# A change to a kernel

A Trainium2 kernel in raw Bass. Each change is traced through the code before it is run; then its result is given, and at the end why.

## The inputs

From the reference program:

~~~python
D_MODEL = 1024
BATCH = 1
SEQ = 512
DEPTH = 1
SB_HEADS = 8
SB_HEAD_DIM = 64
SB_WIDTH = SB_HEADS * SB_HEAD_DIM
SB_BLOCK = 128
POOL_WINDOWS = (2, 4, 8, 16)
POOL_GROUPS = 4
POOL_GROUP_DIM = 64
POOL_WIDTH = POOL_GROUPS * POOL_GROUP_DIM
GM_GROUPS = 4
GM_GROUP_DIM = 64
GM_WIDTH = GM_GROUPS * GM_GROUP_DIM
GM_CHUNK = 128
N_BRANCH = 3
D_FF = 4 * D_MODEL
RMS_EPS = 1e-6
IN_SIZES = (SB_WIDTH, SB_WIDTH, SB_WIDTH, POOL_WIDTH, GM_WIDTH, GM_WIDTH, N_BRANCH * D_MODEL)
D_IN = sum(IN_SIZES)
IN_SPLITS = tuple(int(s) for s in np.cumsum(IN_SIZES)[:-1])
GRID_W = 64
CTX_LEN = 256
N_MOD = 6
DIFF_HEADS = 4
DIFF_DH = 64
DIFF_VD = 2 * DIFF_DH
ATTN_WIDTH = DIFF_HEADS * DIFF_VD
HY_WIDTH = D_MODEL - ATTN_WIDTH
HY_ORDER = 2
HY_DIRS = 2
HY_EMB_DIM = 33
HY_BANDS = (HY_EMB_DIM - 1) // 2
HY_FILTER_ORDER = 64
HY_DECAY_TARGET = 1e-2
HY_FAST_DECAY_PCT = 0.3
HY_SLOW_DECAY_PCT = 1.5
Q_COLS = DIFF_HEADS * 2 * DIFF_DH
K_COLS = Q_COLS
V_COLS = ATTN_WIDTH
D_FF_2 = 2816
def setup_inputs(seed=0):
    out = dict(first_inputs(seed))
    for name, value in second_inputs(seed + 1).items():
        if name != "x":
            out[name + "_2"] = value
    return out
def setup_inputs(seed=0):
    import zlib
    import numpy as np
    out = dict(_drawn_inputs(seed))
    spreads = {}
    factors = {'gm_gain': 4.725,
     'b_spatial': 3.06,
     'ctx_2': 5.292,
     'c_ctx_2': 3.176,
     'b_mod_2': 7.126,
     'norm_mix_2': 8.0,
     'norm_ffn_2': 8.0,
     'lam_q1_2': 64.0,
     'lam_k1_2': 8.0,
     'lam_q2_2': 23.056,
     'lam_k2_2': 8.0,
     'subln_2': 40.313,
     'hy_conv_b_2': 43.025,
     'hy_b1_2': 3.642,
     'hy_b2_2': 2.741,
     'hy_freq_2': 8.0,
     'hy_norm_2': 39.978,
     'ffn_conv_b_2': 44.365,
     'final_norm_2': 2.799}
    for name, (base, spread) in spreads.items():
        noise = np.random.default_rng([zlib.crc32(name.encode()), seed]).standard_normal(out[name].shape)
        drawn = base * np.exp(spread * noise) if base else spread * noise
        out[name] = __import__('jax').numpy.asarray(drawn.astype(out[name].dtype))
    for name, factor in factors.items():
        out[name] = (out[name] * factor).astype(out[name].dtype)
    return out
~~~

## The kernel

This version passes the check below. Parts that the changes do not touch are left out, as marked.

~~~python
import numpy as np
import concourse.bass as bass
from concourse import mybir
from concourse.alu_op_type import AluOpType as ALU
from contextlib import ExitStack
F32 = mybir.dt.float32
F32R = mybir.dt.float32r
ACT = mybir.ActivationFunctionType
P = 128
S = 512
D = 1024
CHUNK = 2048
UNIT = 1024
SLOTS = 4
RAWS = 4
# ... lines 16 to 23 left out
def plan():
    out = []
    def pack(blocks, kind="w"):
        cur, n = [], 0
        for b in blocks:
            cur.append(b)
            n += b[3]
            if n == CHUNK:
                out.append((kind, cur))
                cur, n = [], 0
        if cur:
            out.append((kind, cur))
    def colmajor(name, c0, nm, kt=8):
        return [(name, k * P, c0 + m * P, P) for m in range(nm) for k in range(kt)]
    def wide(name, c0, n, ks, w=512):
        return [(name, k * P, c0 + j * w, w) for j in range(n) for k in ks]
    pack(colmajor("w_in", 1536, 4))
    pack(wide("w_in", 2048, 1, range(8), 256))
    pack(colmajor("w_in", 0, 8))
    pack(wide("w_in", 1024, 1, range(8)))
# ... lines 44 to 59 left out
    def with_spectrum(name, ks, order):
        pack(wide(name, 0, 2, ks))
        out.extend(("taps", [((order, e, k), 0, 0, 512) for k in range(4)]) for e in range(2))
    with_spectrum("w_out", range(8), 0)
    for hf in range(2):
# ... lines 65 to 71 left out
        if hf == 0:
            pack(wide("w_ff_out", 0, 2, range(16)))
            for i, ms in ((1, heavy), (4, heavy), (7, heavy), (9, light), (12, heavy)):
                out.insert(n0 + i, mod(ms.pop(0)))
        else:
            with_spectrum("w_ff_out", range(16, 32), 1)
# ... lines 78 to 81 left out
    pack(wide("w_in_2", 1024, 1, range(8)))
# ... lines 83 to 93 left out
    pack(wide("w_out_2", 0, 2, range(8)))
    for a, n in ((0, 12), (12, 10)):
        for m in range(a, a + n):
            pack([("ffn_w_up_2", k * P, o + m * P, P) for o in (0, 2816) for k in range(8)])
        pack(wide("ffn_w_down_2", 0, 2, range(a, a + n)))
# ... lines 99 to 133 left out
LOADS = list(RAW_AT)
# ... lines 135 to 138 left out
KT = range(8)
def unit(name, r, c, occ=0):
    return AT[name, r, c][occ][0]
class Waits:
    def __init__(self, engine, signal):
        self.engine, self.find, self.past = engine, signal, {}
    def wait_ge(self, name, n):
        s, before = self.find(name)
        if n > 0 and self.past.get(s.name, 0) < before + n:
            self.past[s.name] = before + n
            self.engine.wait_ge(s, before + n)
SHARED = {"sq": (("n1", 4), ("gm", 4), ("o", 8), ("nc", 2), ("nf", 8), ("s2", 16), ("n5", 4), ("o2", 8), ("dn", 9)),
          "sx": (("n2", 4), ("n3", 4)),
          "r": (("n1", 4), ("gm", 1), ("n2", 4), ("nc", 1), ("n3", 4), ("n5", 1)),
# ... lines 153 to 159 stand in the diff
          "zv": (("n3", 4), ("n4", 8)),
# ... lines 161 to 167 stand in the diff
          "p_score": (("p_sc", 24), ("p_ds", 16)),
          "p_weight": (("p_lk", 24), ("p_dt", 16)),
          "p_value": (("p_val", 24), ("p_dv", 16)),
          "p_narrow": (("p_ff", 32), ("p_up", 44)),
          "p_wide": (("p_o", 8), ("p_fo", 16), ("p_o2", 8), ("p_dn", 17)),
          "p_subn": (("p_sn", 4),),
          "high": (("qk_hi", 8), ("mx_hi", 4), ("ot_hi", 4), ("ef_hi", 4), ("g_hi", 12), ("ff_hi", 32), ("qk2_hi", 8),
                   ("ys_hi", 16), ("ug_hi", 22)),
          "low": (("qk_lo", 8), ("mx_lo", 4), ("ot_lo", 4), ("g_lo", 12), ("qk2_lo", 8)),
          "v_side": (("f_red", 21), ("tap_mul", 16), ("pg_pool", 4), ("gm_nv", 4), ("mx_z", 2)),
          "v_gate": (("eg_raw", 6), ("eg_mul", 4), ("ef_v", 8), ("g_mul", 18)),
# ... lines 179 to 182 left out
          "v_wide": (("o_y", 8), ("fo_y", 16), ("o2_v", 8), ("dn_v", 17)),
# ... lines 184 to 186 left out
          "a_first": (("proj_ev", 4), ("gmv_ev", 4), ("v_ev", 4), ("fo_c", 8)),
# ... lines 188 to 196 left out
BEFORE_IT.update({n: (kind, sum(k for _, k in names[:i]))
                  for kind, names in CHAINS.items() for i, (n, _) in enumerate(names)})
# ... lines 199 to 213 left out
def program(nc, a):
    ctx = ExitStack()
    with ctx:
        base = (nc.sbuf_base + 63) // 64 * 64
        names, sems, BANK = {}, {}, {}
        def at(name, kb, shape, dt=F32):
            names[name] = names.get(name, 0) + 1
            return nc.alloc_sbuf_tensor_at(f"{name}_{names[name]}", shape, dt, offset=base + int(kb * 1024))
        def signal(name):
            name, before = BEFORE_IT.get(name, (name, 0))
            if name not in sems:
                sems[name] = ctx.enter_context(nc.semaphore("s_" + name))
            return sems[name], before
        def sem(name):
            return signal(name)[0]
# ... lines 229 to 231 left out
        SPL = [at("spl", k, [P, 1280], F32R) for k in (10, 168)]
        WT = [at("wt", 3 * i, [P, 6, P]) for i in range(2)]
        HTh, HTl = at("HTh", 16, [P, 8, S], F32R), at("HTl", 32, [P, 8, S], F32R)
        TAB = [[at("tab", k, [P, 2, UNIT], F32R) for k in ks] for ks in ((128, 136), (32, 96))]
        RAW = [at("raw", 48 + 4 * i, [P, UNIT]) for i in range(RAWS)]
        WH = [at("wh", 64 + 4 * i, [P, UNIT], F32R) for i in range(SLOTS)]
        WL = [at("wl", 80 + 4 * i, [P, UNIT], F32R) for i in range(SLOTS)]
        FFh, FFl = at("FFh", 96, [P, 16, S], F32R), at("FFl", 128, [P, 16, S], F32R)
        QKh, QKl = at("QKh", 96, [P, 8, S], F32R), at("QKl", 112, [P, 8, S], F32R)
        MTh, MTl = QKh, QKl
        DELT, DEC = at("delt", 128, [P, CHUNK]), at("dec", 144, [P, CHUNK])
# ... lines 243 to 248 stand in the diff
        O2h, O2l = at("O2h", 128, [P, 4, S], F32R), at("O2l", 144, [P, 4, S], F32R)
        XO, SQO = at("xo", 136, [P, 4, S]), at("sqo", 128, [P, P])
        V2 = at("V2", 152, [P, 6, S])
        CS = at("cs", 152, [P, 2, S])
        EM = [[at("em", 164 + 3 * (2 * i + j), [P, 768]) for j in range(2)] for i in range(2)]
        U = at("U", 96, [P, 4, 1536])
        KF = [at("kf", 120 + 4 * i, [P, 2, S]) for i in range(2)]
        EDh, EDl = at("EDh", 152, [P, 4, S], F32R), at("EDl", 160, [P, 4, S], F32R)
        YS = [(at("ysh", k, [P, 2, S], F32R), at("ysl", k + 4, [P, 2, S], F32R)) for k in (0, 8, 168)]
        O3h, O3l = at("O3h", 152, [P, 4, S], F32R), at("O3l", 160, [P, 4, S], F32R)
        XN3, XN4 = at("xn3", 168, [P, 4, S]), at("xn4", 96, [P, 4, D])
# ... lines 260 to 271 left out
        SRT = at("smallring", 206.75, [P, 128])
        WPT = at("wpool", 207.25, [P, 2, 64])
        RD = at("rd", 207.25, [P, 32])
        PS = ctx.enter_context(nc.psum_tensor("PS", [P, 8, S], F32))
# ... lines 276 to 283 left out
        NF, N3, NC = SRT[:, 72:96], SRT[:, 0:16], SRT[:, 16:24]
        ND = [SRT[:, 96 + 8 * i:104 + 8 * i] for i in range(4)]
        N4, NL, N5 = SRT[:, 24:48], SRT[:, 48:72], SRT[:, 72:88]
        def T(k, n=S):
# ... lines 288 to 304 left out
        TAIL = {"w_out": unit("w_out", 0, S), "w_ff_out": unit("w_ff_out", 24 * P, S), "w_out_2": unit("w_out_2", 0, S),
# ... lines 306 to 346 left out
        def FO_OUT(hf, n, i):
            return 4 * n + i + 1 if hf == 0 else 8 + 2 * i + 1 if n else i + 1
        def tensor_program(engine):
# ... lines 350 to 354 left out
            turns = [tuple(range(8))]
            def bank(key, s, n, among=None):
                among = among or turns[0]
                i = place.get(among, -1) + 1
                place[among] = i
                b = among[i % len(among)]
                if drained[b] is not None:
                    e.wait_ge(drained[b][0], drained[b][1])
                drained[b] = (s, n)
                BANK[key] = b
                return b
# ... lines 366 to 375 left out
            def tp(out, in_):
                return nc.tensor.transpose(out, in_, IDENT)
            def weights(name, r, c, occ=0):
                u, o, n = AT[name, r, c][occ]
                if u != at_unit[0]:
                    assert u == at_unit[0] + 1
                    at_unit[0] = u
                    fresh[0] = u > 0
                    s, n_low = lows(u)
                    e.wait_ge(s, n_low)
                k = u % SLOTS
                return WH[k][:, o:o + n], WL[k][:, o:o + n]
# ... lines 388 to 404 left out
            def rehearse(n):
                for _ in range(n):
                    tp(PS[:, 7, 3 * P:4 * P], IDENT)
            e.wait_ge("ident", 1)
            rehearse(36)
            for i in range(4):
# ... lines 411 to 413 left out
                for k in KT:
                    if i == 0:
                        bank(("n1", k), "n1_lo", k + 1, tuple(range(8)))
                    m = tp(PS[:, BANK["n1", k], i * P:(i + 1) * P], Y[:, i, k * P:(k + 1) * P])
                    if i == 3:
                        m.then_inc(sem("p_n1"), 1)
            RING6, RING2 = tuple(range(6)), (6, 7)
            def first_group(key, s, n, c, done):
                b = bank(key, s, n, RING6)
# ... lines 423 to 433 left out
            def feature_group(key, s, n, c, ready, done):
                b = bank(key, s, n, RING6)
                for k in KT:
# ... lines 437 to 446 left out
            def first(k):
# ... lines 448 to 451 left out
                elif k < 12:
                    if k == 4:
                        for i in range(4):
                            bank(("gmv", i), "gmv_ev", i + 1, RING6)
                        for kk in KT:
# ... lines 457 to 459 left out
                else:
                    if k == 12:
                        for i in range(4):
                            bank(("v", i), "v_ev", V_TURN.index(i) + 1, RING6)
                    token_step("v", k - 12, 1024, S, "p_v", V_TURN)
            def filter_layer(l):
                b = bank(("filt", l), "f_red", 7 * l + 1, RING2)
# ... lines 467 to 473 left out
            def taps(i, o):
                n = 4 * i + 2 * o
                for d in range(2):
                    bank(("tap", n + d), "tap_mul", n + d + 1, RING2)
# ... lines 478 to 483 left out
            def mix(q):
                b = bank(("mix", q), *(("mx_lo", q + 1) if q < 2 else ("mx_z", q - 1)), RING2)
# ... lines 486 to 508 left out
            def scores(p):
                h, ss = SB[2 * p]
                c = h // 2
                for i in range(2):
                    bank(("z", 2 * p + i), "sb_e2", 2 * p + i + 1, ZB)
# ... lines 514 to 536 left out
            def values(p):
                h, ss = SB[2 * p]
                if ss[0] == 3:
                    bank(("o", h // 2), "ot_lo", h // 2 + 1, OB)
# ... lines 541 to 550 left out
            def early(f):
                g, part = divmod(f, 4)
                if part == 0:
                    bank(("eg", g), "eg_raw", g + 1, RING2)
# ... lines 555 to 577 left out
            for q in range(4):
                b = bank(("eb", q), "eg_mul", q + 1)
# ... lines 580 to 584 left out
            for m in range(EARLY):
                b = bank(("ef", m), "ef_v", 4 * m + 1)
# ... lines 587 to 590 left out
            for m in range(EARLY, 8):
                q = m - EARLY
                for g in range(3):
                    b = bank(("gate", q, g), "g_sig", 3 * q + g + 1)
                    for k in KT:
                        i = mm3(PS[:, b, :], weights("w_in", k * P, 2304 + g * D + m * P), HT(k), k == 0, k == 7)
                    i.then_inc(sem("p_gate"), 1)
                for g, (name, ks, o) in enumerate((("w_br_sb", 4, 0), ("w_br_pool", 2, 4), ("w_br_gm", 2, 6))):
                    b = bank(("branch", q, g), "g_mul", 3 * q + g + 1)
# ... lines 600 to 602 left out
            def wide(n, key, s, count, name, ks, x, done, ready=None, between=None):
                bs = [bank((key, 4 * n + i), s, count(i)) for i in range(4)]
                for j, k in enumerate(ks):
                    if between:
                        between(j)
                    wk = weights(name, k * P, n * S)
                    if ready:
                        e.wait_ge(*ready(j))
                    h, l = x(j)
                    for i in range(4):
                        m = mm3(PS[:, bs[i], :], (h[:, i * P:(i + 1) * P], l[:, i * P:(i + 1) * P]), wk, j == 0,
                                j == len(ks) - 1)
                        if j == len(ks) - 1:
                            m.then_inc(sem(done), 1)
            def rows(n, key, s, count, name, ks, x, done, ready=None, among=None, between=None, split=False):
# ... lines 618 to 620 left out
                def step(i, j, wk, part=0):
                    if j == 0:
                        bs.append(bank((key, 4 * n + i + part), s, count(i + part), among))
# ... lines 624 to 638 left out
                for i in range(4):
                    for part in parts(i):
                        for j in range(head, last + 1):
# ... lines 642 to 645 left out
                            if between:
                                between(i, j)
# ... lines 648 to 650 left out
            for n, half_of in ((0, wide), (1, rows)):
                half_of(n, "out", "o_sq", lambda i: 4 * n + i + 1, "w_out", KT, lambda k: tile(MTh, MTl, k), "p_o", mt_ready)
            def spectrum(o, part):
# ... lines 654 to 657 left out
                else:
                    among = tuple(BANK["out" if o == 0 else ("fo", 1), i] for i in range(1, 5))
                for k in range(4):
                    w = weights((o, part, k), 0, 0)
                    for f in range(2):
                        if k == 0:
                            bank(("spec", q, f, 0), "sp_d", 8 * o + 4 * part + 2 * f + 2, among)
                            bank(("spec", q, f, 1), "sp_q", 4 * o + 2 * part + f + 1, among)
# ... lines 666 to 670 left out
            def first_part(o):
                return tuple(BANK["spec", 2 * o, f, k] for f in range(2) for k in range(2))
            def others(o):
                return tuple(x for x in range(8) if x not in first_part(o))
# ... lines 675 to 678 left out
            def turn(key, kd, xn, ready, s, done, among=tuple(range(8))):
                for k in range(kd):
                    b = bank((key, k), *s(k), among)
                    for i in range(4):
                        e.wait_ge(ready, i + 1)
                        r = tp(PS[:, b, i * P:(i + 1) * P], xn[:, i, k * P:(k + 1) * P])
                    r.then_inc(sem(done), 1)
            spectrum(0, 0)
            turn("n2", 8, Y, "n2_xn", split_out("n2"), "p_n2", others(0))
            spectrum(0, 1)
            def FF(k):
                return tile(FFh, FFl, k)
            for hf in range(2):
                for m in range(16):
                    b = bank(("ff", hf, m), "ff_sq", 16 * hf + m + 1,
                             others(0) if hf == 0 and m < 4 else None)
                    for k in KT:
                        if hf == 0 and m == 0:
# ... lines 697 to 720 stand in the diff
            for m in range(4):
                b = bank(("q2", m), "rp_cp", m + 1, others(1) if m < 2 else None)
                for k in KT:
                    e.wait_ge(*LOW_DONE("n3", k))
                    i = mm3(PS[:, b, :], weights("w_in_2", k * P, m * P), HT(k), k == 0, k == 7)
                i.then_inc(sem("p_q2"), 1)
            for m in range(4):
                b0, b1 = bank(("kc", m), "kc_lo", m + 1), bank(("kx", m), "rp_cp", 4 + m + 1)
                for k in KT:
                    e.wait_ge("nc_lp", 2)
                    w = weights("w_in_2", k * P, S + m * P)
# ... lines 732 to 736 left out
            bs = [bank(("v2", i), *V2_READY(i)) for i in range(6)]
# ... lines 738 to 771 left out
            def diff_turn(n):
# ... lines 773 to 775 left out
                for k in range(6):
                    i = tp(flat[:, k * P:(k + 1) * P], EM[n % 2][0][:, k * P:(k + 1) * P])
# ... lines 778 to 788 left out
            def hyena_part(j, part):
                if part == 0:
                    bank(("hy", j), "hc_v", 6 * j + 6, RING2)
# ... lines 792 to 799 left out
            def hyena_group(j):
                bank(("hy", j), "hc_v", 6 * j + 6, GROUP_AT[j])
                for k in KT:
                    i = mm3(PS[:, BANK["hy", j], :], weights("w_in_2", k * P, 1536 + j * P), HT(k), k == 0, k == 7)
                i.then_inc(sem("p_hy"), 1)
            def hyena_turn(j):
                b = bank(("ht", j), *(("fu_v", 2 * j + 2) if j < 4 else ("u_ev", j - 3)), HT_AT.get(j, RING4))
                e.wait_ge("hc_v", 6 * j + 6)
                for i in range(4):
                    r = tp(PS[:, b, i * P:(i + 1) * P], T(HSLOT(j))[:, i * P:(i + 1) * P])
                r.then_inc(sem("p_ht"), 1)
            def sub_turn(h):
                b = bank(("sn", h), "o2_lo", h + 1, RING4)
                e.wait_ge("sn_x", 4 * h + 4)
                for i in range(4):
                    r = tp(PS[:, b, i * P:(i + 1) * P], XO[:, i, h * P:(h + 1) * P])
# ... lines 816 to 833 left out
            def first_forward():
                b = [bank(("fw", 0, c), "pr_v", 4, RING4) for c in range(2)]
# ... lines 836 to 849 left out
            def forward(o, f):
                n = 4 * o + f
                for c in range(2):
                    b = bank(("fw", n, c), "pr_v", 6 * n + 4, (6,) if (n, c) == (5, 1) else RING4)
# ... lines 854 to 858 left out
            def backward(o, f):
                n = 4 * o + f
                y = n % 3
                for c in range(2):
                    e.wait_ge("ys_lo", 2 * n + c + 1)
                    for q in range(2):
                        if f == 0:
                            a = 2 * c + q
                            bank(("acc", o, a), *(("ac_q", 2 * o + a - 1) if a > 1 else ("ac_v", 4 * o + 2 * a + 2)),
# ... lines 868 to 911 left out
            banks0 = [bank(("o2", i), "o2_v", i + 1, RING4) for i in range(4)]
            wide2(0, banks0, [(O2, c) for c in range(4)])
            turn("n5", 4, XN3, "n5_xn", split_out("n5"), "p_n5", ACC)
            wide2(0, banks0, [(O3, c) for c in range(4, 8)])
            def turn_n4(hf, tiles):
                for k in KT:
                    if k % 2 == 0 and tiles[0] == 2 * hf:
                        bank(("n4", hf, k // 2), *Z_HALF(k + 1, hf), RING4 if hf == 0 else tuple(BANK["o2", 4 + i] for i in range(4)))
                    for i in tiles:
                        e.wait_ge("n4_xn", i + 1)
                        c = 256 * (k % 2) + P * (i % 2)
                        m = tp(PS[:, BANK["n4", hf, k // 2], c:c + P], XN4[:, i, k * P:(k + 1) * P])
                    if k % 2 and tiles[-1] == 2 * hf + 1:
                        m.then_inc(sem("p_n4"), 1)
            rows(1, "o2", "o2_v", lambda i: 4 + i + 1, "w_out_2", KT, lambda c: tile(*(O2 if c < 4 else O3), c % 4), "p_o2",
                 among=tuple(BANK["n5", k] for k in range(4)), between=lambda i, j: turn_n4(0, (0, 1)) if (i, j) == (3, 1) else None)
            FIRST = [(m, q) for m in range(2) for q in range(2)]
            for m, q in FIRST:
                bank(("up", m, q), "uc_v", 7 * m + 6 + q, RING4)
            def up_early(m, q):
                c, out = HALF(0), PS[:, BANK["up", m, q], HALF(0)]
                for k in KT:
# ... lines 934 to 937 left out
                for k in KT:
# ... lines 939 to 946 left out
            for m, q in FIRST:
                c = HALF(1)
                for k in KT:
# ... lines 950 to 953 left out
            early_banks = tuple(BANK["up", m, q] for m, q in FIRST)
            turns[0] = tuple(x for x in range(8) if x not in early_banks) + early_banks
            for first_m, count in ((0, 12), (12, 10)):
                for m in range(first_m, first_m + count):
                    for q in range(2 if m > 1 else 0):
                        b = bank(("up", m, q), "uc_v", 7 * m + (6 if q == 0 else 7))
                        for k in KT:
                            i = mm3(PS[:, b, :], weights("ffn_w_up_2", k * P, 2816 * q + m * P), HT(k), k == 0, k == 7)
                        i.then_inc(sem("p_up"), 1)
                for n in range(2):
# ... lines 964 to 968 left out
                    else:
                        wide(*down)
        def scalar_program(engine):
# ... lines 972 to 974 left out
            def weights(upto):
                while done[0] <= min(upto, NU - 1):
                    u = done[0]
                    if u not in PRE:
                        i, n = RAW_AT["unit", u, 0], UNITS[u][2]
                        e.wait_ge(f"d_raw{i % RAWS}", 16 * (i // RAWS + 1))
                        if u >= SLOTS:
                            e.wait_ge("w_used", u - SLOTS + 1)
                        act(WH[u % SLOTS][:, :n], RAW[i % RAWS][:, :n], ACT.Copy).then_inc(sem("w_hi"), 1)
                    done[0] += 1
# ... lines 985 to 996 left out
            for k in KT:
                if k == 4:
                    weights(1)
                e.wait_ge("p_n1", k + 1)
                act(HTh[:, k, :], PS[:, BANK["n1", k], :], ACT.Copy, scale=pp("g_mix_pre", k)).then_inc(sem("n1_hi"), 1)
            def take_values(ts):
                for t in ts:
# ... lines 1004 to 1174 left out
            for k in KT:
                if k == 2:
                    weights(u + 2 * SLOTS - 1)
                e.wait_ge("p_n2", k + 1)
                act(HTh[:, k, :], PS[:, BANK["n2", k], :], ACT.Copy, scale=pp("g_ff_pre", k)).then_inc(sem("n2_hi"), 1)
            weights(unit((0, 1, 3), 0, 0) + SLOTS - 1)
            for hf in range(2):
                for m in range(16):
# ... lines 1183 to 1187 left out
                        e.wait_ge(f"d_kd{q}", 16)
                    act(T(q % 2), PS[:, BANK["ff", hf, m], :], ACT.Relu).then_inc(sem("ff_relu"), 1)
                    e.wait_ge("ff_sq", q + 1)
                    if hf:
                        e.wait_ge("p_fo", 8)
                    act(FFh[:, m, :], T(2 + q % 2), ACT.Copy).then_inc(sem("ff_hi"), 1)
                    if q == 0:
                        take_spectrum(0, 1)
                    if q == 28:
                        e.wait_ge("d_ct", 16)
                        for i in range(2):
# ... lines 1199 to 1204 stand in the diff
                    e.wait_ge("nf_sq", q - 1)
                    act(T(q % 2), half(Y, i, n), ACT.Square,
                        accum_out=NF[:, 2 * i + n:2 * i + n + 1]).then_inc(sem("nf_sq"), 1)
                if hf == 0:
                    for n in range(2):
                        weights(unit("w_ff_out", 15 * P, n * S) + SLOTS - 1)
                        for i in range(4):
                            e.wait_ge("p_fo", 4 * n + i + 1)
                            act(half(Y, i, n), PS[:, BANK[("fo", 0), 4 * n + i], :], ACT.Copy).then_inc(sem("fo_c"), 1)
            e.wait_ge("ax", 2)
# ... lines 1215 to 1222 stand in the diff
                square_fo(i, 0)
            u = TAIL["w_ff_out"]
            weights(u + SLOTS - 1)
            for i in range(0, 8, 4):
                e.wait_ge("w_used", u)
                act(HCh[:, i:i + 4, :], ZC[:, i:i + 4, :], ACT.Copy).then_inc(sem("nc_hi"), 1)
            for i in range(4):
                square_fo(i, 1)
                root(NF[:, 16 + i:17 + i], NF[:, 8 + i:9 + i], D, "nf_v", 2 * i + 1).then_inc(sem("nf_rt"), 1)
                if i >= 2:
                    weights(u + SLOTS + 2 * (i - 2))
# ... lines 1234 to 1239 left out
            def shifted(key, kd, w, slots, gain, shift, dh):
# ... lines 1241 to 1243 left out
                for k in range(kd):
                    if k % 2:
# ... lines 1246 to 1248 left out
                        act(T(slots[k % len(slots)], w), PS[:, BANK[key, k], :w], ACT.Identity, scale=gain[:, k:k + 1],
# ... lines 1250 to 1256 left out
            shifted("n3", 8, S, (5, 6, 7, 4), AX, MOD[:, 0:8], HTh)
# ... lines 1258 to 1286 left out
            for k in KT:
# ... lines 1288 to 1317 left out
            def conv_center(j):
# ... lines 1319 to 1322 left out
                act(T(HSLOT(j)), PS[:, BANK["hy", j], :], ACT.Identity, scale=pp("hy_conv_w_2", 12 + j),
# ... lines 1324 to 1424 left out
            for k in range(4):
                e.wait_ge("p_n5", k + 1)
                act(O3h[:, k, :], PS[:, BANK["n5", k], :], ACT.Copy, scale=pp("hy_norm_2", k)).then_inc(sem("n5_hi"), 1)
# ... lines 1428 to 1433 left out
            def shifted_half(hf):
# ... lines 1435 to 1438 left out
                for k in KT:
                    if k % 4 > 1:
                        e.wait_ge("p_n4", 4 * hf + k // 2 + 1)
                        if k >= 4:
                            e.wait_ge(*LOW_HALF(k - 4, hf))
                        act(T(4 + k % 4)[:, c], PS[:, BANK["n4", hf, k // 2], HALF(k % 2)], ACT.Identity,
# ... lines 1445 to 1466 left out
            for first_m, count in ((0, 12), (12, 10)):
                for m in range(first_m, first_m + count):
# ... lines 1469 to 1472 left out
                    act(z, PS[:, BANK["up", m, 0], :], ACT.Identity, scale=pp("ffn_conv_w_2", 22 + m),
# ... lines 1474 to 1504 left out
        def vector_program(engine):
            e = Waits(engine, signal)
            tt, ts, stt = nc.vector.tensor_tensor, nc.vector.tensor_scalar, nc.vector.scalar_tensor_tensor
# ... lines 1508 to 1522 left out
            def weights(upto):
                while low[0] <= min(upto, NU - 1):
                    u = low[0]
                    begun = summed[0] < len(MODS) and MODS[summed[0]][2] == u
                    if begun:
                        modulation(summed[0], 0)
                    if u not in POOL_LOW and u not in PRE:
                        n, k = UNITS[u][2], u % SLOTS
                        e.wait_ge("w_hi", highs(u))
                        tt(WL[k][:, :n], RAW[RAW_AT["unit", u, 0] % RAWS][:, :n], f32(WH[k][:, :n]),
                           ALU.subtract).then_inc(sem("lo_dve"), 1)
                    if begun:
                        modulation(summed[0], 1)
                        summed[0] += 1
                    low[0] += 1
            for i in range(4):
# ... lines 1539 to 1541 left out
                ts(Y[:, i, :], X[:, i, :], N1[:, 12 + i:13 + i], None, ALU.mult).then_inc(sem("n1_xn"), 1)
            e.wait_ge("d_c", 16)
            for k in KT:
                e.wait_ge("n1_hi", k + 1)
                stt(HTl[:, k, :], PS[:, BANK["n1", k], :], pp("g_mix_pre", k), f32(HTh[:, k, :]), ALU.mult,
# ... lines 1547 to 1563 left out
            def filter_layer(l):
# ... lines 1565 to 1567 left out
                ts(y, ps, pp(f"hy_b{l + 1}_2"), pp("hy_freq_2"), ALU.add, ALU.mult).then_inc(sem("f_red"), 1)
                e.wait_ge("f_red", 7 * l + 1)
                ts(n, y, 1.0 / (2.0 * np.pi), MAGIC, ALU.mult, ALU.add).then_inc(sem("f_red"), 1)
                e.wait_ge("f_red", 7 * l + 2)
                ts(n, n, MAGIC, None, ALU.subtract).then_inc(sem("f_red"), 1)
# ... lines 1573 to 1576 left out
                ts(y, y, 3.1415925, -3.1415925, ALU.min, ALU.max).then_inc(sem("f_red"), 1)
# ... lines 1578 to 1714 left out
            def scaled(key, r, i):
# ... lines 1716 to 1718 left out
                ts(Y[:, i, :], X[:, i, :], r[:, 12 + i:13 + i], None, ALU.mult).then_inc(sem(key + "_xn"), 1)
# ... lines 1720 to 1729 left out
            for i in range(4):
# ... lines 1731 to 1733 left out
                elif i:
                    scaled("n2", N2, i - 1)
# ... lines 1736 to 1741 left out
            for i in (2, 3):
                scaled("n2", N2, i)
# ... lines 1744 to 1758 left out
            for k in KT:
# ... lines 1760 to 1762 left out
                stt(HTl[:, k, :], PS[:, BANK["n2", k], :], pp("g_ff_pre", k), f32(HTh[:, k, :]), ALU.mult,
                    ALU.subtract).then_inc(sem("n2_lo"), 1)
            weights(unit((0, 1, 3), 0, 0) + SLOTS - 1)
            for hf in range(2):
                for m in range(16):
# ... lines 1768 to 1770 left out
                    e.wait_ge("ff_lo", q - 1)
                    if q < 2:
                        e.wait_ge(f"d_kd{2 + q}", 16)
                    stt(T(2 + q % 2), PS[:, BANK["ff", hf, m], :], 0.0, T(q % 2), ALU.max, ALU.mult).then_inc(sem("ff_sq"), 1)
                    if q == 0:
                        spectrum(0, 1)
                    if q == 28:
                        e.wait_ge("mod_acc", HEAVY_STEPS)
                        tt(MOD[:, 0:16], MOD[:, 0:16], pp("b_mod_2", 0, 16), ALU.add).then_inc(sem("mod_add"), 1)
                        tt(MODC[:, 0:16], MODC[:, 0:16], pp("b_mod_2", 0, 16), ALU.add).then_inc(sem("mod_add"), 1)
                        e.wait_ge("mod_add", 2)
# ... lines 1782 to 1789 stand in the diff
                e.wait_ge("p_fo", 8 + 4 * n + i + 1)
                e.wait_ge("fo_c", 8)
                tt(half(Y, i, n), PS[:, BANK[("fo", 1), 4 * n + i], :], half(Y, i, n), ALU.add).then_inc(sem("fo_y"), 1)
            def gain_ff(i, n):
# ... lines 1794 to 1799 stand in the diff
            for i in range(4):
                gain_ff(i, 0)
            u = TAIL["w_ff_out"]
            weights(u + SLOTS - 1)
            for i in range(4):
                out_ff(i, 1)
                if i == 3:
                    weights(u + SLOTS + 1)
                elif i:
                    scaled("n3", N3, i - 1)
                total(NF, i, "nf_v", "nf_sq")
                gain_ff(i, 1)
                factor(NF, i, "nf_v", "nf_rt")
                e.wait_ge("fo_y", 8 + 2 * i + 2)
# ... lines 1814 to 1816 left out
            for i in (2, 3):
                scaled("n3", N3, i)
            def shifted(key, kd, w, slots, gain, shift, dh, dl):
# ... lines 1820 to 1824 left out
                for k in range(kd):
                    if k % 2 == 0:
                        e.wait_ge("p_" + key, k + 1)
                        e.wait_ge("ax", 2 if key == "n3" else 3)
                        if k >= len(slots):
                            e.wait_ge(*LOW_DONE(key, k - len(slots)))
                        ts(T(slots[k % len(slots)], w), PS[:, BANK[key, k], :w], gain[:, k:k + 1], shift[:, k:k + 1],
                           ALU.mult, ALU.add).then_inc(sem(key + "_zv"), 1)
                    if key == "n3" and k == 2:
                        spectrum(1, 0, (1,))
                    if key == "n3" and k == 6:
# ... lines 1836 to 1841 left out
            shifted("n3", 8, S, (5, 6, 7, 4), AX, MOD[:, 0:8], HTh, HTl)
# ... lines 1843 to 1873 left out
            for k in KT:
# ... lines 1875 to 1877 left out
            for i in V2_TURN:
# ... lines 1879 to 1881 left out
                ts(V2[:, i, :], PS[:, BANK["v2", i], :], 2.0 ** -10, None, ALU.mult).then_inc(sem("v2_evv"), 1)
# ... lines 1883 to 1890 left out
            ts(LR[:, 2:4], LR[:, 2:4], 2.0 ** 118, None, ALU.min).then_inc(sem("lam_v"), 1)
# ... lines 1892 to 1894 left out
            ts(LAM, LAM, lam_init, None, ALU.subtract).then_inc(sem("lam_v"), 1)
            ts(SUBG, pp("subln_2"), 1.0 - lam_init, None, ALU.mult).then_inc(sem("lam_v"), 1)
# ... lines 1897 to 1921 left out
            def diff_weights(n):
# ... lines 1923 to 1928 left out
                ts(r[:, 4:5], r[:, 2:3], q[:, 1:2], LAM, ALU.mult, ALU.mult).then_inc(sem("df_r"), 1)
# ... lines 1930 to 1983 left out
            ts(sums, q, 2.0 ** 100, 0.0625, ALU.is_lt, ALU.mult).then_inc(sem("sub_v"), 1)
            ts(r, q, 2.0 ** 100, 2.0 ** 21, ALU.min, ALU.mult).then_inc(sem("sub_v"), 1)
# ... lines 1986 to 2022 left out
            for i in range(4):
                ts(XN3[:, i, :], U[:, i, 0:512], N5[:, 12 + i:13 + i], None, ALU.mult).then_inc(sem("n5_xn"), 1)
            weights(unit("w_out_2", 3 * P, 0) + SLOTS - 1)
            for k in range(4):
                e.wait_ge("n5_hi", k + 1)
                stt(O3l[:, k, :], PS[:, BANK["n5", k], :], pp("hy_norm_2", k), f32(O3h[:, k, :]), ALU.mult,
# ... lines 2029 to 2041 left out
            def shifted_half(hf):
# ... lines 2043 to 2048 left out
                for k in KT:
                    if k % 4 < 2:
                        e.wait_ge("p_n4", 4 * hf + k // 2 + 1)
# ... lines 2052 to 2054 left out
                        ts(T(4 + k % 4)[:, c], PS[:, BANK["n4", hf, k // 2], HALF(k % 2)], AFF[:, k:k + 1],
# ... lines 2056 to 2062 left out
            def scaled_n4(i):
                factor(N4, i, "n4_v", "n4_rt")
                ts(XN4[:, i, :], X[:, i, :], N4[:, 20 + i:21 + i], None, ALU.mult).then_inc(sem("n4_xn"), 1)
# ... lines 2066 to 2084 left out
            def last_tile():
# ... lines 2086 to 2088 left out
                for c in range(2):
                    cols, wide = slice(256 * c, 256 * c + 256), slice(S + 256 * c, S + 256 * c + 256)
                    e.wait_ge("p_dn", 16 + c)
                    tt(z[:, cols], PS[:, BANK[("dn", 12), 7 + c], 0:256], BC[0][:, wide], ALU.mult).then_inc(sem("dn_v"), 1)
# ... lines 2093 to 2095 left out
                    tt(y[:, wide], x[:, cols], g[:, wide], ALU.mult).then_inc(sem("fin_y"), 1)
# ... lines 2097 to 2105 left out
                ts(y[:, S:], y[:, S:], NL[:, 23:24], None, ALU.mult).then_inc(sem("fin"), 1)
# ... lines 2107 to 2142 left out
        def gpsimd_program(engine):
# ... lines 2144 to 2146 left out
            def weights(upto):
                while low[0] <= min(upto, NU - 1):
                    u = low[0]
                    if u in POOL_LOW:
                        n, k = UNITS[u][2], u % SLOTS
                        e.wait_ge("w_hi", highs(u))
                        tt(WL[k][:, :n], RAW[RAW_AT["unit", u, 0] % RAWS][:, :n], f32(WH[k][:, :n]),
                           ALU.subtract).then_inc(sem("lo_pool"), 1)
                    if u in PRE:
                        load_pre(u)
                    low[0] += 1
# ... lines 2158 to 2250 left out
            engine.dma_start(BC[0][:, :], a["silu"][1, :].partition_broadcast(P)).then_inc(sem("d_sx"), 16)
# ... lines 2252 to 2260 left out
            e.wait_ge("w_used", TAIL["w_ff_out"])
            load_tables(1, 1)
            for i in range(0, 8, 4):
                e.wait_ge("nc_hi", i // 4 + 1)
                tt(HCl[:, i:i + 4, :], ZC[:, i:i + 4, :], f32(HCh[:, i:i + 4, :]), ALU.subtract).then_inc(sem("nc_lp"), 1)
# ... lines 2266 to 2323 left out
        def sync_program(engine):
            e = Waits(engine, signal)
            loaded = [0]
            def load():
                n = loaded[0]
                kind, x, h = LOADS[n]
# ... lines 2330 to 2335 left out
                j, o, w = (MODS[x][0], h * UNIT, UNIT) if kind == "mod" else UNITS[x]
# ... lines 2337 to 2346 left out
            def weights(upto):
                while loaded[0] < len(LOADS):
                    kind, x, _ = LOADS[loaded[0] - RAWS]
                    if (x if kind == "unit" else MODS[x][2]) > upto:
                        return
                    load()
# ... lines 2353 to 2363 left out
            engine.dma_start(DELT[:, :], a["delt"].partition_broadcast(P)).then_inc(sem("d_w4"), 16)
            engine.dma_start(SKIP[:, :], a["hy_skip"].partition_broadcast(1)).then_inc(sem("d_w4"), 16)
            e.wait_ge("p_n1", 8)
# ... lines 2367 to 2369 left out
            for g in range(4):
                engine.dma_start(BB[64 * (g % 2):64 * (g % 2) + 64, g // 2, :],
                                 a["b_spatial"][g, :].partition_broadcast(64)).then_inc(sem("d_g"), 16)
            engine.dma_start(GMG, a["gm_gain"].partition_broadcast(P)).then_inc(sem("d_g"), 16)
# ... lines 2374 to 2392 left out
            e.wait_ge("d_silu", 16)
            engine.dma_start(SC[:, :], a["silu"][0, :].partition_broadcast(P)).then_inc(sem("d_sc"), 16)
            for m in range(EARLY, 8):
                if m == EARLY + 1:
                    e.wait_ge("ef_v", 8)
                    engine.dma_start(BC[0][:, :], a["g_mix_post"].partition_broadcast(P)).then_inc(sem("d_bc0"), 16)
                    engine.dma_start(BC[1][:, :], a["g_ff_post"].partition_broadcast(P)).then_inc(sem("d_bc1"), 16)
                    e.wait_ge("p_val", 24)
                    engine.dma_start(X[:, :, :], a["xc"].rearrange("(t p) d -> p t d", p=P)).then_inc(sem("d_xa"), 16)
                weights(unit("w_br_gm", 0, m * P) + SLOTS - 1)
            weights(unit("w_ff_in", 0, 24 * P))
# ... lines 2404 to 2410 stand in the diff
            weights(unit((1, 1, 3), 0, 0) + SLOTS - 1)
            e.wait_ge("mod_acc", MOD_STEPS[-1])
            engine.dma_start(LAMT[:, 0:256], a["lam"].partition_broadcast(P)).then_inc(sem("d_lam"), 16)
            e.wait_ge("mod_add", 3)
            for i, c in enumerate((40, 16)):
# ... lines 2416 to 2422 stand in the diff
            weights(unit("w_in_2", 0, 1536 + (AHEAD - 1) * P) + SLOTS - 1)
            def kd_done():
                for k in range(8):
                    e.wait_ge(f"d_kd{k}", 32)
            def load_spectrum(n):
                o, f = divmod(n, 4)
                if n >= 2:
                    e.wait_ge("pr_v", 6 * (n - 2) + 4)
                engine.dma_start(KF[n % 2][:, :, :], a["kd"][o, f]).then_inc(sem(f"d_kf{n % 2}"), 16)
            e.wait_ge("p_ds", 16)
            kd_done()
# ... lines 2434 to 2446 left out
            engine.dma_start(BC[1][:, :], a["final_norm"].partition_broadcast(P)).then_inc(sem("d_fn"), 16)
# ... lines 2448 to 2456 left out
        block = ctx.enter_context(nc.Block())
# ... lines 2458 to 2470 left out
def constants():
# ... lines 2472 to 2495 left out
    negt = -tl[taps].reshape(4, P).T
# ... lines 2497 to 2500 left out
    out["spec"] = halves(spec.reshape(2, 4, P, 256).transpose(2, 0, 1, 3).reshape(P, CHUNK))
# ... lines 2502 to 2513 left out
    out["pp"] = {"invw": invw, "negt": negt, "cnt": cnt.reshape(P, 32)}
    return out
def mod_features(m):
    at = np.arange(256)
# ... lines 2518 to 2521 left out
def kernel(**inputs):
# ... lines 2523 to 2526 left out
    def flat(n):
        return i[n].reshape(i[n].shape[1:]) if i[n].shape[0] == 1 else i[n]
    mats = {n: flat(n) for n in ("w_in", "w_br_sb", "w_br_pool", "w_br_gm", "w_out", "w_ff_in", "w_ff_out",
# ... lines 2530 to 2533 left out
    for j, (kind, blocks) in enumerate(chunks):
        if kind == "taps":
            continue
        if kind == "mod":
            w = mats["w_mod_2"][:, mod_features(blocks[0][2] // 256)].T.reshape(2, P, 8, P)
            ws[j] = w.transpose(1, 0, 3, 2).reshape(P, CHUNK)
            continue
        if kind == "pre":
# ... lines 2542 to 2544 left out
        at = 0
# ... lines 2546 to 2549 left out
    for n, k in PP_SIZES:
        o = PP[n][0]
        if n in c["pp"]:
            ppv[:, o:o + k] = c["pp"][n]
        elif n.startswith("hy_b") or n == "hy_freq_2":
            ppv[:, o] = np.tile(i[n].reshape(-1), 2)
        else:
            ppv[:, o:o + k] = i[n].reshape(k, P).T
    for first in GATES:
        o = PP["b_mod_2"][0] + 2 * first
        ppv[:, o:o + 8] = i["b_mod_2"].reshape(-1)[first * 256:first * 256 + D].reshape(P, 8)
    arrays = {
# ... lines 2562 to 2567 stand in the diff
        "gm_gain": i["gm_gain"][0], "g_mix_post": i["g_mix_post"][0], "g_ff_post": i["g_ff_post"][0],
        "final_norm": i["final_norm_2"], "hy_skip": i["hy_skip_2"].reshape(-1),
        "lam": np.concatenate([i[n].reshape(-1) for n in ("lam_q1_2", "lam_q2_2", "lam_k1_2", "lam_k2_2")]),
        "hy_w4_2": i["hy_w4_2"][0].reshape(64, 2, 2, S).transpose(2, 0, 1, 3).reshape(P, D),
    }
    for n in ("hy_w1_2", "hy_w2_2", "hy_w3_2"):
        arrays[n] = np.tile(i[n][0], (1, 2))
    arrays = {k: np.ascontiguousarray(v) for k, v in arrays.items()}
    nc = bacc.Bacc("TRN2", target_bir_lowering=False, num_devices=1)
    args = {k: nc.dram_tensor("in_" + k, list(v.shape), F32, kind="ExternalInput").ap() for k, v in arrays.items()}
    args["out"] = nc.dram_tensor("out", [S, D], F32, kind="ExternalOutput").ap()
    args["kd"] = nc.dram_tensor("kd", [2, 4, P, 2, S], F32, kind="Internal").ap()
# ... lines 2580 to 2585 stand in the diff
    got = r.results[0]["out"]
    return np.concatenate([got[:256], got[256:][::-1]], axis=0)[None]
~~~

## The check

Each version is built for the chip and then run in the instruction-level simulator with its race detector on. The run must end, and the outputs must be finite and agree with the reference within bounds. A version can fail by a data race, a semaphore race, a deadlock, NaN or inf, wrong values, a read of memory that it has not written, or a refusal by the build. The simulator fills memory that was never written with NaN and refuses most reads of bytes that still belong to an earlier tile.

## Change 1, to the kernel above

~~~diff
--- before.py
+++ after.py
@@ -153,7 +153,7 @@
           "v": tuple((n, 8) for n in ("no", "nf", "n4", "nl")),
           "rt": (("n1", 4), ("gm", 1), ("no", 4), ("nc", 1), ("nf", 4), ("n5", 1), ("n4", 4), ("nl", 4)),
           "rx": (("n2", 4), ("n3", 4)),
-          "xn": (("n1", 4), ("n2", 4), ("nc", 2), ("n3", 4), ("n5", 4), ("n4", 4)),
+          "xn": (("n1", 4), ("n2", 4), ("nc", 8), ("n3", 4), ("n5", 4), ("n4", 4)),
           "hi": (("n1", 8), ("n2", 8), ("nc", 2), ("n3", 8), ("n5", 4), ("n4", 16)),
           "lo": (("n1", 8), ("n2", 8), ("n3", 6), ("n5", 4), ("n4", 12)),
           "lp": (("nc", 2), ("n3", 2), ("n4", 4)),
@@ -161,7 +161,7 @@
           "za": (("nc", 8), ("n3", 4), ("n4", 8))}
 BEFORE_IT = {f"{n}_{kind}": (kind, sum(k for _, k in names[:i]))
              for kind, names in SHARED.items() for i, (n, _) in enumerate(names)}
-CHAINS = {"p_turn": (("p_n1", 8), ("p_n2", 8), ("p_nc", 4), ("p_n3", 8), ("p_n5", 4), ("p_n4", 8)),
+CHAINS = {"p_turn": (("p_n1", 8), ("p_n2", 8), ("p_n3", 8), ("p_n5", 4), ("p_n4", 8)),
           "p_first": (("p_proj", 4), ("p_gmv", 4), ("p_qk", 8), ("p_v", 4)),
           "p_side": (("p_filt", 3), ("p_tap", 16), ("p_mix", 4)),
           "p_early": (("p_eg", 6), ("p_eb", 4), ("p_ef", 2)),
@@ -243,6 +243,7 @@
         SKIP = at("skip", 152, [1, D])
         OTh, OTl = at("OTh", 128, [P, 8, S], F32R), at("OTl", 144, [P, 8, S], F32R)
         CT, ZC = at("ct", 184, [P, 2, D]), at("zc", 40, [P, 8, 256])
+        CF, CROW = at("cf", 184, [P, 8, 256]), at("crow", 192, [P, 256])
         HCh, HCl = at("HCh", 136, [P, 8, 256], F32R), at("HCl", 128, [P, 8, 256], F32R)
         KTh, KTl = at("KTh", 96, [P, 4, 768], F32R), at("KTl", 108, [P, 4, 768], F32R)
         QTh, QTl = at("QTh", 120, [P, 4, S], F32R), at("QTl", 144, [P, 4, S], F32R)
@@ -697,24 +698,12 @@
                             e.wait_ge("n2_lo", k + 1)
                         i = mm3(PS[:, b, :], weights("w_ff_in", k * P, (16 * hf + m) * P), HT(k), k == 0, k == 7)
                     i.then_inc(sem("p_ff"), 1)
-                def context(j):
-                    if j % 3 == 2 and j < 12:
-                        q = j // 3
-                        out = [BANK[("fo", 1), i] for i in range(4)]
-                        b = bank(("nc", q), "nc_za", 2 * q + 2, tuple(x for x in turns[0] if x not in out)[:2])
-                        for k in (2 * q, 2 * q + 1):
-                            for t in range(2):
-                                e.wait_ge("nc_xn", t + 1)
-                                c = (2 * (k % 2) + t) * P
-                                m = tp(PS[:, b, c:c + P], CT[:, t, k * P:(k + 1) * P])
-                        m.then_inc(sem("p_nc"), 1)
                 ffs = ("w_ff_out", range(16 * hf, 16 * hf + 16), FF, "p_fo", lambda k: ("ff_lo", 16 * hf + k + 1))
                 for n in range(2):
                     if hf and n:
                         rows(n, ("fo", hf), "fo_y", lambda i: FO_OUT(hf, n, i), *ffs)
                     else:
-                        wide(n, ("fo", hf), "fo_y" if hf else "fo_c", lambda i: FO_OUT(hf, n, i), *ffs,
-                             between=context if hf else None)
+                        wide(n, ("fo", hf), "fo_y" if hf else "fo_c", lambda i: FO_OUT(hf, n, i), *ffs)
             spectrum(1, 0)
             turn("n3", 8, Y, "n3_xn", shifted_out("n3"), "p_n3", others(1))
             spectrum(1, 1)
@@ -1199,6 +1188,13 @@
                             e.wait_ge("nc_sq", i)
                             act(BC[0][:, :], CT[:, i, :], ACT.Square, accum_out=NC[:, i:i + 1]).then_inc(sem("nc_sq"), 1)
                         root(NC[:, 4:6], NC[:, 0:2], D, "nc_sq", 2).then_inc(sem("nc_rt"), 1)
+                        engine.dma_start(CF[:, :, :], a["ctx_t"]).then_inc(sem("d_cf"), 16)
+                    if q == 29:
+                        e.wait_ge("nc_r", 1)
+                        engine.dma_start(a["crow"][0, :].rearrange("(p t) -> p t", p=P), NC[:, 6:8]).then_inc(sem("d_nc"), 16)
+                    if q == 30:
+                        e.wait_ge("d_nc", 16)
+                        engine.dma_start(CROW[:, :], a["crow"][0, :].partition_broadcast(P)).then_inc(sem("d_crow"), 16)
                 def square_fo(i, n):
                     q = 4 * n + i
                     e.wait_ge("fo_y", FO_OUT(1, n, i))
@@ -1215,8 +1211,8 @@
             for k in KT:
                 if k % 2 == 0:
                     weights(unit("w_ff_out", (18 + 3 * k // 2) * P, 0) + SLOTS - 1)
-                e.wait_ge("p_nc", k // 2 + 1)
-                act(ZC[:, k, :], PS[:, BANK["nc", k // 2], k % 2 * 256:k % 2 * 256 + 256], ACT.Identity,
+                e.wait_ge("nc_xn", k + 1)
+                act(ZC[:, k, :], CF[:, k, :], ACT.Identity,
                     scale=AC[:, k:k + 1], bias=MODC[:, k:k + 1]).then_inc(sem("nc_za"), 1)
             weights(unit("w_ff_out", 31 * P, 0) + SLOTS - 1)
             for i in range(4):
@@ -1782,8 +1778,6 @@
                         stt(AX, MOD[:, 8:16], 1.0, pp("norm_mix_2", 0, 8), ALU.add, ALU.mult).then_inc(sem("ax"), 1)
                         stt(AC, MODC[:, 8:16], 1.0, pp("norm_mix_2", 0, 8), ALU.add, ALU.mult).then_inc(sem("ax"), 1)
                         factor_of(NC, 2, "nc_r", "nc_rt")
-                        for i in range(2):
-                            ts(CT[:, i, :], CT[:, i, :], NC[:, 6 + i:7 + i], None, ALU.mult).then_inc(sem("nc_xn"), 1)
                 if hf == 0:
                     weights(unit("w_ff_out", 15 * P, S) + SLOTS - 1)
             def out_ff(i, n):
@@ -1794,6 +1788,11 @@
                 e.wait_ge("nf_sq", 4 * n + i + 1)
                 e.wait_ge("d_bc1", 16)
                 tt(half(Y, i, n), half(Y, i, n), BC[1][:, n * S:(n + 1) * S], ALU.mult).then_inc(sem("fo_y"), 1)
+            e.wait_ge("d_cf", 16)
+            e.wait_ge("d_crow", 16)
+            for k in KT:
+                weights(unit("w_ff_out", (16 + k) * P, 0) + SLOTS - 1)
+                tt(CF[:, k, :], CF[:, k, :], CROW[:, :], ALU.mult).then_inc(sem("nc_xn"), 1)
             weights(unit("w_ff_out", 31 * P, 0) + SLOTS - 1)
             for i in range(4):
                 out_ff(i, 0)
@@ -2404,7 +2403,7 @@
             for k in range(4, 8):
                 e.wait_ge(f"d_kd{k}", 16)
             e.wait_ge("mod_acc", HEAVY_STEPS)
-            engine.dma_start(CT[:, :, :], a["ctx"].rearrange("(t p) d -> p t d", p=P)).then_inc(sem("d_ct"), 16)
+            engine.dma_start(CT[:, :, :], a["ctx"].rearrange("(p t) d -> p t d", p=P)).then_inc(sem("d_ct"), 16)
             weights(unit((1, 0, 1), 0, 0) + SLOTS - 1)
             e.wait_ge("p_fo", 16)
             engine.dma_start(CS[:, :, :], a["rope"]).then_inc(sem("d_cs"), 16)
@@ -2416,7 +2415,7 @@
                 engine.dma_start(a["gates"][i, :].rearrange("(p k) -> p k", p=P), MOD[:, c:c + 8]).then_inc(sem("d_gate"), 16)
             weights(unit("w_in_2", 0, 1536) + SLOTS - 1)
             e.wait_ge("d_gate", 32)
-            e.wait_ge("nc_sq", 2)
+            e.wait_ge("nc_xn", 8)
             e.wait_ge("fo_y", 16)
             for i in range(2):
                 engine.dma_start(BC[i][:, :], a["gates"][i, :].partition_broadcast(P)).then_inc(sem(f"d_gate{i}"), 16)
@@ -2562,6 +2561,7 @@
         "ws": ws, "pp": ppv, "cst": c["cst"], "rope": c["rope"], "zt": c["zt"], "delt": c["delt"],
         "spec": c["spec"], "wd": np.stack(wd),
         "x": i["x"][0], "xc": i["x"][0][token_of_column()], "ctx": i["ctx_2"][0],
+        "ctx_t": i["ctx_2"][0].T.reshape(8, P, 256).transpose(1, 0, 2),
         "w_spatial": np.ascontiguousarray(i["w_spatial"][0].transpose(2, 0, 1)),
         "w_pool": np.ascontiguousarray(i["w_pool"][0].reshape(2, 2, 64, 64).transpose(1, 2, 0, 3).reshape(P, 2, 64)),
         "b_spatial": np.ascontiguousarray(np.tile(i["b_spatial"][0], (1, 4))),
@@ -2580,6 +2580,7 @@
     args["taps"] = nc.dram_tensor("taps", [2, 2, P, 4, S], F32, kind="Internal").ap()
     args["silu"] = nc.dram_tensor("silu", [2, D], F32, kind="Internal").ap()
     args["gates"] = nc.dram_tensor("gates", [2, D], F32, kind="Internal").ap()
+    args["crow"] = nc.dram_tensor("crow", [1, 256], F32, kind="Internal").ap()
     args["xs"] = nc.dram_tensor("xs", [S, D], F32, kind="Internal").ap()
     program(nc, args)
     r = run(nc, [{"in_" + k: v for k, v in arrays.items()}], core_ids=[0])
~~~

### Trace

1. The diff in order:
   - `SHARED["xn"]`: the `nc` share goes from 2 to 8.
   - `CHAINS["p_turn"]`: loses `("p_nc", 4)`.
   - New `CF` (184 KiB, [P,8,256]) and `CROW` (192 KiB, [P,256]).
   - Tensor program: `context`, with its four transpose groups and `nc` banks, goes.
   - Scalar program at q = 28, 29, 30: DMAs `d_cf`, `d_nc`, `d_crow`.
   - The ZC activation reads `CF` after `nc_xn` instead of PSUM after `p_nc`.
   - Vector program: the two CT scalings go; a loop of eight `tt(CF, CF, CROW)` with `weights` calls is added.
   - Sync program: CT is loaded as `(p t)`; the gate loads wait `nc_xn` 8 instead of `nc_sq` 2.
   - Host: arrays `ctx_t` and internal DRAM `crow`.

2. Semaphore bases. `xn` is n1 4, n2 4, nc 8, so nc starts at 8 and n3 at 16. The vector loop runs k = 0..7, each with one `then_inc(sem("nc_xn"), 1)`, giving 9..16. The n3 increments come later, in `scaled("n3", ...)` on the same engine. The old two increments are deleted. In `p_turn`, n3 now starts at 16 with no increments missing, since `m.then_inc(sem("p_nc"), 1)` went too. Counts agree.

3. Layout of values. CT partition p, slot t now holds token 2p+t. The squares put that token's sum in `NC[:, i:i+1]`, and the factor lands in `NC[:, 6:8]`, the columns the deleted scaling used. The store `"(p t) -> p t"` writes crow[2p+t], so crow is in token order. `ctx_t` is `.T.reshape(8, P, 256).transpose(1, 0, 2)`: partition p, slot k is channel 128k+p, columns in token order. The old transposes put slot k, token 128t+p at column t·128+p, also token order. `scale=AC[:, k:k+1]` still fits channel k.

4. Is CF written while CT is still read? CF and CT both cover 184..192 KiB. The scalar program issues the CF DMA after `root(NC[:, 4:6], NC[:, 0:2], D, "nc_sq", 2)`, which takes `nc_sq` 2 as its wait, so both squares have completed before the issue. The deleted transposes and scalings were the other CT users. Closed.

5. CROW at 192..193 KiB: whose bytes? The placement of `BC` is left out. The squares use `BC[0]` as scratch, and the sync wait guarding its reload was `nc_sq` 2, now `nc_xn` 8, which fits CROW lying in `BC[0]`. Under that reading, the scratch writes precede `nc_r` (squares, root, factor), the scalar program waits `nc_r` 1 and `d_nc` 16 before loading CROW, and the gates reload follows all eight reads. Ordered if so; the printed lines show no other owner.

6. DRAM round trip. The store waits `nc_r` 1 (9+1 = 10 on `r`), so the vector write of `NC[:, 6:8]` has landed. The load waits `d_nc` 16. The Trainium skill's DMA page says only the full completion count orders a dependent DMA, and that is the wait used. `d_cf`, `d_nc` and `d_crow` each serve one DMA. Plain copies from the scalar queue are legal.

7. Deadlock around q = 28..31? Vector at q = 28 runs `factor_of` once the scalar root is done. Scalar at q = 29 waits `nc_r` 1, which follows; at q = 30 it waits its own DMA. Vector waits `d_crow` only after its q = 31 `stt`. Scalar at q = 31 needs `ff_sq` 32, which precedes that vector wait. No cycle.

8. Deadlock in the weight rings? Let u0 = unit("w_ff_out", 2048, 0); each unit holds two 512-wide blocks.
   - Scalar, before `nc_xn`: k=0 casts through u0+4, k=2 (row 21) u0+5, k=4 (row 24) u0+7, k=6 (row 27) u0+8.
   - Vector: k=0,1 subtracts through u0+3, k=2,3 u0+4, k=4,5 u0+5, k=6,7 u0+6.
   - Vector needs w_hi: k=2 needs u0+4 (scalar k=0), k=4 needs u0+5 (scalar k=2), k=6 needs u0+6 (scalar k=4). Each is earlier.
   - Scalar needs `w_used` u−3: k=4 needs u0+4, k=6 needs u0+5. Even if that means the first matmul of u0+5, its low half comes from vector k=4, which needs nothing from scalar k=6.
   - Afterwards scalar goes to u0+10, needing `w_used` u0+7; vector's `weights(unit("w_ff_out", 31 * P, 0) + SLOTS - 1)` supplies low u0+7 from the hi made at scalar k=4.
   
   No cycle.

9. What did the removed `p_nc` wait also protect? ZC at 40..48 KiB lies in the second half of HTl (32..48), read by the `ff` matmuls. `p_nc` came after them. Now `act(ZC...)` waits `nc_xn`, which follows vector's `stt` of q = 31 on the last ff bank; scalar's own relu of that bank also precedes in order. All 32 ff groups are therefore finished. Closed.

10. Next users of 184..192 KiB. If the T slots 4..7 lie there (placement left out), `shifted("n3")` writes them on both engines. Scalar does so after its CF reads, with `square_fo`'s `e.wait_ge("nf_sq", q - 1)` between the two, a wait for scalar squares queued after the ZC loop. Vector first passes `gain_ff`'s `e.wait_ge("nf_sq", 4 * n + i + 1)`, signalled by scalar squares queued after the ZC loop. Ordered through completion.

11. PSUM banks. `nc` used a separate two-bank tuple, so the `place` entry of `turns[0]` is unchanged. The `drained` entries for those banks revert to earlier users, whose counts are still produced. `wide` accepts `between=None`. Nothing printed still reads `BANK["nc", ...]`.

12. Same-engine neighbours and operands. `tt` takes two SBUF inputs starting at partition 0, [P,256] each, in place over equal addresses. Each k touches its own CF slice, so no vector read follows a vector write. ZC is read by `act(HCh...)` after the intervening squares with their `nf_sq` waits, unchanged.

13. Sync program: `nc_xn` 8 depends on the CT load, issued earlier there, and on streamed weights. By the time sync reaches it, it has waited `p_fo` 16 and loaded beyond these units. No stall.

14. Weighing: no fault was met. The riskiest access is the CROW load at 192 KiB, closed by `nc_r`/`d_nc` before it and `nc_xn` 8 before the gates reload, with the left-out `BC` address as the remaining doubt. The forecast is that the version passes.

Verdict before the run: it passes the check (chance of passing: 83 in 100).

### Result

The version passed the check. It also gave the right result on a Trainium2 chip.

## Why change 1 passed

A near version failed with a data race:

~~~text
RaceCondition: Single-core race (core 0)
WRITE(Y_1_122) without proper synchronization with prior op READ(Y_1_122) which is PE instruction #3467, but this WRITE is only synchronized with PE instructions through #3439.
Prior Instruction I-4033 :  PE Matmult wait:S[s_xn]>=14 out=[dt.float32@PS_set+1920:[[4096, 128], [1, 128]]] in=[dt.float32@cst_1_129_set:[[512, 128], [1, 128]], dt.float32@Y_1_122_set+3072:[[4096, 128], [1, 128]]] start_tensor_calc=True stop_tensor_calc=True is_transpose=True tile_size=(128, 128) tile_position=(0, 0)  update:S[s_p_turn]++1
[cut]
~~~

From that version to this one:

~~~diff
--- before.py
+++ after.py
@@ -154,5 +154,5 @@
           "rt": (("n1", 4), ("gm", 1), ("no", 4), ("nc", 1), ("nf", 4), ("n5", 1), ("n4", 4), ("nl", 4)),
           "rx": (("n2", 4), ("n3", 4)),
-          "xn": (("n1", 4), ("n2", 4), ("nc", 2), ("n3", 4), ("n5", 4), ("n4", 4)),
+          "xn": (("n1", 4), ("n2", 4), ("nc", 8), ("n3", 4), ("n5", 4), ("n4", 4)),
           "hi": (("n1", 8), ("n2", 8), ("nc", 2), ("n3", 8), ("n5", 4), ("n4", 16)),
           "lo": (("n1", 8), ("n2", 8), ("n3", 6), ("n5", 4), ("n4", 12)),
~~~

The easiest place to break was the count behind the shared semaphore `xn`. `BEFORE_IT` gives each name the sum of the shares before it, so `nc` starts at 4 + 4 = 8 and n3 at 8 plus the `nc` share. The new vector loop increments `nc_xn` eight times, through `tt(CF[:, k, :], CF[:, k, :], CROW[:, :], ALU.mult)`. With `("nc", 8)`, n3 starts at 16, exactly where those eight increments end.

The near version kept `("nc", 2)`; that is the only line that differs. Then n3 starts at 10, although `nc` still drives the semaphore to 16. A wait for n3's fourth tile becomes 10 + 4 = 14, and the message shows just that: `wait:S[s_xn]>=14` on a transpose reading `Y_1_122`. Six of the eight `nc` increments satisfy it, before `scaled("n3", ...)` has run. The transposes may therefore start, and a later write of Y is not ordered after that read. The message cuts off the writing instruction. In the passing version the same wait is 20, which needs n3's own fourth increment. The rule comes from the code (`BEFORE_IT`, `Waits.wait_ge`); the message confirms it.

The trace in hindsight. The forecast was right. Step 2 decided it: `nc` starts at 8, eight increments give 9..16, and n3 starts at 16; recounted, these hold, and they are the exact point where the near version fails. Step 8's unit counts also recount: rows 21, 24 and 27 give casts through u0+5, u0+7 and u0+8, and each cast vector needs at k=2, 4 and 6 comes from an earlier scalar trip.

Step 5 rested on a guess about the address of `BC`, and step 10 on the left-out placement of the T slots; the result settles both as free of a race in the simulator. Step 14 called the CROW load the riskiest access, while the near version's run shows the `xn` share to be a place that does break.

To carry over. When a change alters how many increments a phase makes on a semaphore shared through a table of per-phase counts, recount that phase's entry against its increments and recompute the base of every later phase, since a short entry lets later waits be met by the earlier phase.
